# A change to a kernel

A Trainium2 kernel in Tile. Each change is traced through the code before it is run; then its result is given, and at the end why.

## The inputs

From the reference program:

~~~python
D_MODEL = 1024
BATCH = 1
SEQ = 512
DEPTH = 2
HEAD_DIM = 64
RET_HEADS = 8
DIL_HEADS = 8
SB_HEADS = D_MODEL // HEAD_DIM
RET_WIDTH = RET_HEADS * HEAD_DIM
DIL_WIDTH = DIL_HEADS * HEAD_DIM
SB_WIDTH = SB_HEADS * HEAD_DIM
HYB_IN = 4 * RET_WIDTH + 3 * DIL_WIDTH
D_FF = 2816
BLOCK = 128
RET_CHUNK = 128
RET_ROPE_THETA = 10000.0
ROPE_THETA = 500000.0
ROPE_DIM = HEAD_DIM // 4
DILATED_PATTERNS = ((128, 1), (512, 4), (2048, 16))
NORM_EPS = 1e-6
GN_EPS = 1e-5
N_EVEN = (DEPTH + 1) // 2
N_ODD = DEPTH // 2
kernel_name = "hybrid_retention_dilated_stickbreaking_macaron"
_drawn_inputs = setup_inputs
def setup_inputs(seed: int = 0) -> dict:
    key = jax.random.key(seed)
    ks = jax.random.split(key, 16)
    f32 = jnp.float32
    def gain(k, shape):
        return 1.0 + 0.02 * jax.random.normal(k, shape, f32)
    def dense(k, shape, fan_in):
        return jax.random.normal(k, shape, f32) * (fan_in ** -0.5)
    return {
        'x': jax.random.normal(ks[0], (BATCH, SEQ, D_MODEL), f32),
        'ffn1_norm': gain(ks[1], (DEPTH, D_MODEL)),
        'ffn1_w_in': dense(ks[2], (DEPTH, D_MODEL, 2 * D_FF), D_MODEL),
        'ffn1_w_out': dense(ks[3], (DEPTH, D_FF, D_MODEL), D_FF),
        'mix_norm': gain(ks[4], (DEPTH, D_MODEL)),
        'ffn2_norm': gain(ks[5], (DEPTH, D_MODEL)),
        'ffn2_w_in': dense(ks[6], (DEPTH, D_MODEL, 2 * D_FF), D_MODEL),
        'ffn2_w_out': dense(ks[7], (DEPTH, D_FF, D_MODEL), D_FF),
        'hyb_w_in': dense(ks[8], (N_EVEN, D_MODEL, HYB_IN), D_MODEL),
        'ret_gn': gain(ks[9], (N_EVEN, RET_WIDTH)),
        'hyb_w_out': dense(ks[10], (N_EVEN, RET_WIDTH + DIL_WIDTH, D_MODEL), RET_WIDTH + DIL_WIDTH),
        'sb_w_in': dense(ks[11], (N_ODD, D_MODEL, 3 * SB_WIDTH), D_MODEL),
        'sb_w_out': dense(ks[12], (N_ODD, SB_WIDTH, D_MODEL), SB_WIDTH),
        'final_norm': gain(ks[13], (D_MODEL,)),
    }
def setup_inputs(seed=0):
    import zlib
    import numpy as np
    out = dict(_drawn_inputs(seed))
    spreads = {}
    factors = {'ffn1_norm': 4.032, 'ffn2_norm': 5.363, 'ret_gn': 25.967, 'final_norm': 7.548}
    for name, (base, spread) in spreads.items():
        noise = np.random.default_rng([zlib.crc32(name.encode()), seed]).standard_normal(out[name].shape)
        drawn = base * np.exp(spread * noise) if base else spread * noise
        out[name] = __import__('jax').numpy.asarray(drawn.astype(out[name].dtype))
    for name, factor in factors.items():
        out[name] = (out[name] * factor).astype(out[name].dtype)
    return out
~~~

## The kernel

This version passes the check below.

~~~python
from contextlib import ExitStack
import numpy as np
import concourse.bass as bass
import concourse.tile as tile
from concourse import mybir
from concourse._compat import with_exitstack
F32 = mybir.dt.float32
F32R = mybir.dt.float32r
AF = mybir.ActivationFunctionType
ALU = mybir.AluOpType
P = 128
SEQ = 512
D = 1024
DFF = 2816
KC = D // P
FC = DFF // P
NB = SEQ // P
DH = 64
NEG = -1.0e30
NORM_EPS = 1e-6
GN_EPS = 1e-5
@with_exitstack
def trunk(ctx: ExitStack, tc: tile.TileContext, a: dict, out: bass.AP):
    nc = tc.nc
    cpool = ctx.enter_context(tc.tile_pool(name="cpool", bufs=1))
    wraw = ctx.enter_context(tc.tile_pool(name="wraw", bufs=4))
    whl = ctx.enter_context(tc.tile_pool(name="whl", bufs=3))
    dram = ctx.enter_context(tc.tile_pool(name="dram", bufs=1, space=bass.MemoryType.DRAM))
    hpool = ctx.enter_context(tc.tile_pool(name="hpool", bufs=1))
    big = ctx.enter_context(tc.tile_pool(name="big", bufs=1))
    tmp = ctx.enter_context(tc.tile_pool(name="tmp", bufs=1))
    psum = ctx.enter_context(tc.tile_pool(name="psum", bufs=1, space=bass.MemoryType.PSUM))
    SLOTS = {"qk": 4, "v": 4, **{f"o{i}": 1 for i in range(8)}, "sp": 3, "ah": 3, "misc": 1}
    TMPS = {"t": 5, "tp": 2, "r": 1, "r2": 1, "c2": 3, "st": 3, "oo": 2}
    BANK = {"acc": 3, "po": 1, "att": 4}
    count = [0]
    def nm(s):
        count[0] += 1
        return f"{s}_{count[0]}"
    def T(shape=(P, SEQ), dt=F32, tag="t"):
        return tmp.tile(list(shape), dt, tag=tag, name=nm(tag), bufs=TMPS[tag])
    def B(shape, dt, tag):
        return big.tile(list(shape), dt, tag=tag, name=nm(tag), bufs=SLOTS[tag])
    def PS(tag):
        return psum.tile([P, SEQ], F32, tag=tag, name=nm(tag), bufs=BANK[tag])
    def ACC():
        return PS("acc")
    def ATT():
        return PS("att")
    utags = [t for t, n in SLOTS.items() for _ in range(n)]
    def f32(ap):
        return ap.bitcast(F32)
    act = {"set": None, "load": None, "used": []}
    nosync = mybir.DependencyInfo(mybir.DependencyClass.NoSync, mybir.DependencyReason.DATA)
    def act_set(name):
        if act["set"] == name:
            return
        ld = nc.scalar.preload_act_table_set(name)
        for i in act["used"]:
            tc.add_manual_dep(ld.ins, i.name, nosync, reason="table set order")
        act.update(set=name, load=ld.ins, used=[])
    def func(o, i, f, **kw):
        r = nc.scalar.activation(out=o, in_=i, func=f, **kw)
        tc.add_manual_dep(r.ins, act["load"].name, nosync, reason="table set order")
        act["used"].append(r.ins)
        return r
    LNEXP = "natural_log_exp_and_others"
    SILU = "silu_and_others"
    order = {"on": False, "last": None}
    def ordered(r):
        if order["on"] and order["last"] is not None:
            tc.add_manual_dep(r.ins, order["last"].name, nosync, reason="order on TensorE")
        order["last"] = r.ins
        return r
    def mm(*args, **kw):
        return ordered(nc.tensor.matmul(*args, **kw))
    def tr(*args, **kw):
        return ordered(nc.tensor.transpose(*args, **kw))
    def const(name, cols, dt=F32):
        t = cpool.tile([P, cols], F32, tag=name, name=name)
        nc.sync.dma_start(t, a[name])
        return t
    def const_r(name, cols, tag=None):
        t = cpool.tile([P, cols], F32R, tag=tag or name, name=name)
        raw = T((P, cols))
        nc.sync.dma_start(raw, a[name])
        nc.vector.tensor_copy(t, raw)
        return t
    eps_n = cpool.tile([P, 1], F32, tag="eps_n", name="eps_n")
    nc.vector.memset(eps_n, NORM_EPS)
    one = cpool.tile([P, 1], F32, tag="one", name="one")
    nc.vector.memset(one, 1.0)
    lo_eng = [nc.vector]
    def weight(src, cols, pieces=None):
        raw = wraw.tile([P, 1024], F32, tag="wraw", name=nm("wraw"))
        hl = whl.tile([P, 2, 1024], F32R, tag="whl", name=nm("whl"))
        hi, lo = hl[:, 0, :], hl[:, 1, :]
        if pieces is None:
            nc.sync.dma_start(raw[:, :cols], src)
            nc.scalar.copy(out=hi[:, :cols], in_=raw[:, :cols])
            lo_eng[0].tensor_tensor(out=lo[:, :cols], in0=raw[:, :cols], in1=f32(hi[:, :cols]), op=ALU.subtract)
        else:
            for c0, c1, then in pieces:
                nc.sync.dma_start(raw[:, c0:c1], src[:, c0:c1])
                then()
            for c0, c1, _ in pieces:
                nc.scalar.copy(out=hi[:, c0:c1], in_=raw[:, c0:c1])
                nc.vector.tensor_tensor(out=lo[:, c0:c1], in0=raw[:, c0:c1], in1=f32(hi[:, c0:c1]), op=ALU.subtract)
        return hi, lo
    cut = {}
    centred = {}
    def array_unit(key):
        src = a[key[0]]
        for i in key[1:]:
            src = src[i]
        return src
    def centre(key):
        raw = wraw.tile([P, 1024], F32, tag="wraw", name=nm("wraw"))
        nc.sync.dma_start(raw, array_unit(key))
        s = T()[:, :16]
        w = raw.rearrange("p (g d) -> p g d", d=DH)
        nc.vector.tensor_reduce(out=s, in_=w, axis=mybir.AxisListType.X, op=ALU.add)
        nc.vector.scalar_tensor_tensor(out=w, in0=s[:, :, None].to_broadcast([P, 16, DH]), scalar=-1.0 / DH, in1=w,
                                       op0=ALU.mult, op1=ALU.add)
        name = "centred_" + "_".join(map(str, key[1:]))
        centred[key] = dram.tile([P, 1024], F32, tag=name, name=name)
        nc.sync.dma_start(centred[key], raw)
    def cut_ahead(key, cols):
        hi, lo = weight(centred.get(key, array_unit(key)), cols)
        keep = dram.tile([P, 2, cols], F32, tag="cut_" + "_".join(map(str, key)), name="cut_" + "_".join(map(str, key)))
        for i, part in enumerate((hi, lo)):
            nc.sync.dma_start(keep[:, i, :], f32(part[:, :cols]))
        cut[key] = keep
    turns = [0]
    def weight_cut(key, cols):
        turns[0] += 1
        keep = cut[key]
        if turns[0] % 2 == 0:
            hl = whl.tile([P, 2, 1024], F32R, tag="whl", name=nm("whl"))
            nc.sync.dma_start(f32(hl[:, :, :cols]), keep)
            return hl[:, 0, :], hl[:, 1, :]
        hl = [wraw.tile([P, 1024], F32R, tag="wraw", name=nm("wcut")) for _ in range(2)]
        for i in range(2):
            nc.sync.dma_start(f32(hl[i][:, :cols]), keep[:, i, :])
        return hl
    def unit(key, cols):
        if key in cut:
            return weight_cut(key, cols)
        return weight(array_unit(key), cols)
    def mm3(ps, w, col, rhs_hi, rhs_lo, first, last):
        h, l = w
        mm(ps, h[:, col:col + P], rhs_hi, start=first, stop=False)
        mm(ps, h[:, col:col + P], rhs_lo, start=False, stop=False)
        mm(ps, l[:, col:col + P], rhs_hi, start=False, stop=last)
    def split(hi, lo, src):
        nc.scalar.copy(out=hi, in_=src)
        nc.vector.tensor_tensor(out=lo, in0=src, in1=f32(hi), op=ALU.subtract)
    def split_v(hi, lo, src):
        nc.vector.tensor_copy(out=hi, in_=src)
        nc.vector.tensor_tensor(out=lo, in0=src, in1=f32(hi), op=ALU.subtract)
    hh = [hpool.tile([P, 2, SEQ], F32R, tag=f"h{c}", name=f"h{c}") for c in range(KC)]
    def rstd(ps, eps, eps_t, tag="t", n=SEQ):
        act_set(LNEXP)
        l = T()[:, :n]
        func(l, ps, AF.Ln, bias=eps_t)
        r0 = T()[:, :n]
        func(r0, l, AF.Exp, scale=-0.5)
        b = T()[:, :n]
        nc.vector.scalar_tensor_tensor(out=b, in0=ps, scalar=eps, in1=r0, op0=ALU.add, op1=ALU.mult)
        nc.vector.scalar_tensor_tensor(out=b, in0=b, scalar=-0.5, in1=r0, op0=ALU.mult, op1=ALU.mult)
        r = T(tag=tag)[:, :n]
        nc.vector.scalar_tensor_tensor(out=r, in0=b, scalar=1.5, in1=r0, op0=ALU.add, op1=ALU.mult)
        return r
    def norm_h(c, gcol):
        g = gains[:, gcol + c:gcol + c + 1]
        hi, lo = hh[c][:, 0, :], hh[c][:, 1, :]
        nc.scalar.activation(out=hi, in_=x[c], func=AF.Copy, scale=g)
        nc.vector.scalar_tensor_tensor(out=lo, in0=x[c], scalar=g, in1=f32(hi), op0=ALU.mult, op1=ALU.subtract)
    def norm_sum(c, ss, sl=slice(0, SEQ)):
        if c == 0:
            nc.scalar.activation(out=ss[:, sl], in_=x[c][:, sl], func=AF.Square)
        else:
            s = T()[:, sl]
            nc.scalar.activation(out=s, in_=x[c][:, sl], func=AF.Square)
            nc.vector.tensor_add(out=ss[:, sl], in0=ss[:, sl], in1=s)
    def norm_chunk(c, gcol, ss):
        norm_h(c, gcol)
        norm_sum(c, ss)
    def rsqrt(b):
        r0 = T()
        func(r0, b, AF.Ln)
        func(r0, r0, AF.Exp, scale=-0.5)
        nc.vector.tensor_mul(out=b, in0=b, in1=r0)
        nc.vector.scalar_tensor_tensor(out=b, in0=b, scalar=-0.5, in1=r0, op0=ALU.mult, op1=ALU.mult)
        nc.vector.scalar_tensor_tensor(out=b, in0=b, scalar=1.5, in1=r0, op0=ALU.add, op1=ALU.mult)
        return b
    def norm_r(ss, epsr=None):
        ps = PS("po")
        mm(ps, ones_ms, ss, start=True, stop=True)
        r = rstd(ps, NORM_EPS, eps_n, "r")
        if epsr is not None:
            nc.vector.tensor_scalar(out=epsr, in0=ps, scalar1=NORM_EPS, scalar2=GN_EPS, op0=ALU.add, op1=ALU.mult)
        return r
    def norm_start():
        return hpool.tile([P, SEQ], F32, tag="ss", name=nm("ss"))
    def proj_steps(src, ps, w=None):
        w = w or (unit(src, D) if isinstance(src, tuple) else weight(src, D))
        for k in range(KC):
            mm3(ps, w, k * P, hh[k][:, 0, :], hh[k][:, 1, :], k == 0, k == KC - 1)
            yield
    def proj_tile(*args):
        for _ in proj_steps(*args):
            pass
    PIECES = ((0, 8), (8, 7), (15, 7))
    def out_tile(src, ps, us, sl=slice(0, SEQ), then=None):
        for p0, m in PIECES:
            w = weight(src[:, p0 * P:(p0 + m) * P], m * P)
            for j in range(m):
                f = p0 + j
                mm3(ps[:, sl], w, j * P, us[f][:, 0, sl], us[f][:, 1, sl], f == 0, f == FC - 1)
            if p0 == 0 and then:
                then()
    def add_half(d, ps, sl=slice(0, SEQ)):
        nc.vector.scalar_tensor_tensor(out=x[d][:, sl], in0=ps[:, sl], scalar=0.5, in1=x[d][:, sl],
                                       op0=ALU.mult, op1=ALU.add)
    def out_ffn(w_out, us, gcol, ahead=None):
        ss = norm_start()
        act_set(LNEXP)
        for d in range(KC):
            ps = ACC()
            out_tile(w_out[d], ps, us)
            add_half(d, ps)
            norm_chunk(d, gcol, ss)
            if ahead:
                cut_ahead(*ahead.pop(0))
        return ss
    def out_last(w_out, us, gcol):
        ss = norm_start()
        act_set(LNEXP)
        nlast = 2
        for d in range(KC - nlast):
            ps = ACC()
            out_tile(w_out[d], ps, us)
            add_half(d, ps)
            norm_sum(d, ss)
            nc.scalar.activation(out=x[d], in_=x[d], func=AF.Copy, scale=gains[:, gcol + d:gcol + d + 1])
        hw = SEQ // 2
        halves = [slice(h * hw, h * hw + hw) for h in range(2)]
        pr = [PS("po") if h else ATT() for h in range(2)]
        def tile_half(d, h, then):
            ps = ACC()
            out_tile(w_out[d], ps, us, halves[h], then)
            add_half(d, ps, halves[h])
            q = None
            if d < KC - 1:
                norm_sum(d, ss, halves[h])
            else:
                q = T()[:, :hw]
                nc.scalar.activation(out=q, in_=x[d][:, halves[h]], func=AF.Square)
            nc.scalar.activation(out=x[d][:, halves[h]], in_=x[d][:, halves[h]], func=AF.Copy,
                                 scale=gains[:, gcol + d:gcol + d + 1])
            return q
        def mean(h, s, first):
            mm(pr[h][:, :hw], ones_ms, s, start=first, stop=not first)
        def finish(h, q):
            mean(h, q, False)
            r = rstd(pr[h][:, :hw], NORM_EPS, eps_n, "r", hw)
            for c in range(0, KC, 2):
                y = T(tag="tp" if c % 4 == 0 else "c2")
                for i in range(2):
                    nc.vector.tensor_mul(out=y[:, i * hw:i * hw + hw], in0=x[c + i][:, halves[h]], in1=r)
                nc.sync.dma_start(out[h, c // 2], y)
        then = None
        for h in range(2):
            for d in range(KC - nlast, KC):
                if d == KC - 1:
                    then = lambda: mean(h, ss[:, halves[h]], True)
                q = tile_half(d, h, then)
                then = (lambda q=q: finish(0, q)) if (h, d) == (0, KC - 1) else None
        finish(1, q)
    def out_first(wa, chunks):
        for d in range(KC):
            ps = ACC()
            w = unit((wa, d), 640)
            for f in range(5):
                mm3(ps, w, f * P, chunks[f][:, 0, :], chunks[f][:, 1, :], f == 0, f == 4)
                yield
            nc.vector.tensor_add(out=x[d], in0=ps, in1=x[d])
    def out_second(wb, chunks, gcol):
        ss = norm_start()
        for d0 in range(0, KC, 4):
            ws = [unit((wb, d0 // 2 + i), 768) for i in range(2)]
            ps = [ATT() for _ in range(4)]
            for f in ((0, 1), (2,)):
                for i in range(4):
                    for g in f:
                        mm3(ps[i], ws[i // 2], (i % 2) * 384 + g * P, chunks[5 + g][:, 0, :], chunks[5 + g][:, 1, :],
                            g == 0, g == 2)
            for i in range(4):
                nc.vector.tensor_add(out=x[d0 + i], in0=ps[i], in1=x[d0 + i])
                norm_chunk(d0 + i, gcol, ss)
        return ss
    def ffn(r, w_in, first=None, pieces=None, ahead=None, extra={}):
        us = []
        for f in range(FC):
            pg = ACC()
            proj_tile(w_in[f], pg, first if f == 0 else None)
            if f == 0:
                second = weight(w_in[FC], D, pieces)
                rr = r()
                act_set(SILU)
            t1 = T(tag="tp")
            nc.vector.tensor_mul(out=t1, in0=pg, in1=rr)
            s = T()
            func(s, t1, AF.Silu)
            pu = ATT()
            proj_tile(w_in[FC + f], pu, second if f == 0 else None)
            t2 = T(tag="tp")
            nc.vector.tensor_mul(out=t2, in0=pu, in1=rr)
            nc.vector.tensor_mul(out=t2, in0=t2, in1=s)
            u = B((P, 2, SEQ), F32R, utags[f])
            split(u[:, 0, :], u[:, 1, :], t2)
            us.append(u)
            if ahead and f > 1:
                if f in extra:
                    centre(extra[f])
                cut_ahead(*ahead.pop(0))
        return us
    def token_r(r):
        pt = ATT()
        for t in range(NB):
            tr(pt[:, t * P:(t + 1) * P], r[:, t * P:(t + 1) * P], ident)
        rtm = cpool.tile([P, NB], F32, tag="rtm", name=nm("rtm"))
        nc.vector.tensor_copy(rtm, pt.rearrange("p (b c) -> p b c", c=P)[:, :, 0])
        return rtm
    def values(wsrc, rtm, vs):
        w = []
        for g in range(2):
            pv = ACC()
            for k in range(KC):
                if g == 0 and k % 4 == 0:
                    w.append(unit((*wsrc, k // 4), 1024))
                kk = k % 4
                wh, wl = (p[:, kk * 256:kk * 256 + 256] for p in w[k // 4])
                for t in (2 * g, 2 * g + 1):
                    hi, lo = hh[k][:, 0, t * P:(t + 1) * P], hh[k][:, 1, t * P:(t + 1) * P]
                    o = pv[:, (t % 2) * 256:(t % 2) * 256 + 256]
                    mm(o, hi, wh, start=k == 0 and t % 2 == 0, stop=False, skip_group_check=True)
                    mm(o, hi, wl, start=False, stop=False, skip_group_check=True)
                    mm(o, lo, wh, start=False, stop=k == KC - 1, skip_group_check=True)
                yield
            vv = B((P, 2, 4, 2, DH), F32R, "v")
            for t in (2 * g, 2 * g + 1):
                v = vv[:, t % 2]
                src = pv[:, (t % 2) * 256:(t % 2) * 256 + 256].rearrange("p (h d) -> p h d", d=DH)
                rc = rtm[:, t:t + 1]
                nc.scalar.activation(out=v[:, :, 0, :], in_=src, func=AF.Copy, scale=rc)
                nc.vector.scalar_tensor_tensor(out=v[:, :, 1, :], in0=src, scalar=rc, in1=f32(v[:, :, 0, :]),
                                               op0=ALU.mult, op1=ALU.subtract)
                vs.append(v)
    BANKS = ("B0", "C0", "A0", "B1", "C1", "A1")
    PARTS = {"A0": [(0, 0, 0)], "A1": [(1, 0, 0)], "B0": [(0, 1, 0), (0, 3, 384)], "B1": [(1, 1, 0), (1, 3, 384)],
             "C0": [(0, 2, 0)], "C1": [(1, 2, 0)]}
    WIDTH = {b: 256 if b[0] == "C" else SEQ for b in BANKS}
    WHERE = {(e, j): (b, at) for b, ps in PARTS.items() for e, j, at in ps}
    def hl(b, tag):
        return T((P, 2, 256), F32R, "c2") if b[0] == "C" else B((P, 2, SEQ), F32R, tag)
    def size(j):
        return SEQ - j * P
    H0, H1 = slice(0, DH), slice(DH, P)
    HALF = (H0, H1)
    def cut_two(y, scale, tag):
        t = B((P, 2, SEQ), F32R, tag)
        nc.scalar.activation(out=t[:, 0, :], in_=y, func=AF.Copy, scale=scale)
        nc.vector.scalar_tensor_tensor(out=t[:, 1, :], in0=y, scalar=scale, in1=f32(t[:, 0, :]),
                                       op0=ALU.mult, op1=ALU.subtract)
        return t
    def move(to, rows, e, src):
        nc.sync.dma_start(f32(to[rows, e, :]), f32(src[HALF[e]]))
    def pack_k(y, tag):
        s = cut_two(y, 1.0, tag)
        t = B((P, 2, SEQ), F32R, "qk")
        for e in range(2):
            move(t, H0, e, s[:, 0, :])
            move(t, H1, e, s[:, 1, :])
        return t
    qlo = [cpool.tile([P, 2, SEQ], F32R, tag=f"qlo{i}", name=f"qlo{i}") for i in range(2)]
    for l in qlo:
        nc.gpsimd.memset(f32(l[H1, :, :]), 0.0)
    turn = [0]
    def pack_q(y, tag, scale=1.0):
        s = cut_two(y, scale, tag)
        t = B((P, 2, SEQ), F32R, "qk")
        l = qlo[turn[0] % 2]
        turn[0] += 1
        for e in range(2):
            move(t, H0, e, s[:, 0, :])
            move(t, H1, e, s[:, 0, :])
            move(l, H0, e, s[:, 1, :])
        return t, l
    def scores(ps, q, k, e, qs, ks, by_key, first=True, last=True):
        for i, part in enumerate(q):
            st, mv = (k[:, e, ks], part[:, e, qs]) if by_key else (part[:, e, qs], k[:, e, ks])
            mm(ps, st, mv, start=first and i == 0, stop=last and i == 1, skip_group_check=True)
    def attend(v, p, e, banks, o):
        po = PS("po")
        for j in range(NB):
            b, at = WHERE[e, j]
            n = size(j)
            st = v[j][:, 2 * (p % 2) + e, :, :].rearrange("p a d -> p (a d)")
            for c in range(2):
                mm(po[:, SEQ - n:], st, banks[b][:, c, at:at + n], start=j == 0 and c == 0,
                   stop=j == NB - 1 and c == 1, skip_group_check=True)
        t = T()
        rows, oth = slice(e * DH, e * DH + DH), slice(DH - e * DH, 2 * DH - e * DH)
        nc.scalar.copy(out=t[rows, :], in_=po[oth, :])
        nc.vector.tensor_add(out=o[rows, :], in0=po[rows, :], in1=t[rows, :])
    def out_pair(o, outs):
        oo = B((P, 2, SEQ), F32R, f"o{len(outs)}")
        split(oo[:, 0, :], oo[:, 1, :], o)
        outs.append(oo)
    SOON = 60
    def plain_steps(src, rr, pack, to):
        ps = ACC()
        yield from proj_steps(src, ps)
        plain(ps, rr, pack, to)
    def plain(ps, rr, pack, to):
        with tc.high_priority(offset=SOON):
            y = T(tag="tp")
            nc.vector.tensor_mul(out=y, in0=ps, in1=rr)
            to.append(pack(y))
    def rot_steps(src, cs, mask, pack, to):
        ps = ACC()
        yield from proj_steps(src, ps)
        with tc.high_priority(offset=SOON):
            sh = T(tag="tp")
            nc.vector.stream_shuffle(sh, ps, mask)
            t1 = T(tag="tp")
            nc.vector.tensor_mul(out=t1, in0=ps, in1=cs[:, 0, :])
            nc.vector.tensor_tensor(out=sh, in0=sh, in1=cs[:, 1, :], op=ALU.mult)
            nc.vector.tensor_tensor(out=t1, in0=t1, in1=sh, op=ALU.add)
            to.append(pack(t1))
    def table(src, tag):
        cs = B((P, 2, SEQ), F32, tag)
        nc.sync.dma_start(cs.rearrange("p a t -> p (a t)"), src)
        return cs
    sw_r = [(i + 16) % 32 for i in range(32)]
    sw_d = [i + 8 if i < 8 else i - 8 if i < 16 else i for i in range(32)]
    class Flow:
        def __init__(self, steps):
            self.steps = steps
        def run(self, n):
            for _ in range(n):
                if next(self.steps, self) is self:
                    break
        def until(self, got, n):
            while len(got) < n:
                next(self.steps)
    def heads(e):
        return BANKS[3 * e:3 * e + 3]
    def ret_scores(e, q, k, tag):
        banks = {}
        for b in heads(e):
            ps = ATT()
            for _, j, at in PARTS[b]:
                n = size(j)
                scores(ps[:, at:at + n], q, k, e, slice(j * P, SEQ), slice(j * P, j * P + P), True)
            t = banks[b] = hl(b, tag)
            w = WIDTH[b]
            split(t[:, 0, :w], t[:, 1, :w], ps[:, :w])
            for _, j, at in PARTS[b]:
                nc.gpsimd.affine_select(out=t[:, :, at:at + P], in_=f32(t[:, :, at:at + P]), pattern=[[0, 2], [1, P]],
                                        compare_op=ALU.is_ge, fill=0.0, base=0, channel_multiplier=-1)
        return banks
    def ret_norm(p, o, gate, bd, epsr, outs, flow, n):
        sq = T()
        nc.scalar.activation(out=sq, in_=o, func=AF.Square)
        flow.run(n)
        var = ATT()
        mm(var, bd, sq, start=True, stop=True)
        b = T()
        nc.vector.tensor_add(out=b, in0=var, in1=epsr)
        rs = rsqrt(b)
        nc.vector.scalar_tensor_tensor(out=rs, in0=rs, scalar=gains[:, 56 + p:57 + p], in1=gate,
                                       op0=ALU.mult, op1=ALU.mult)
        nc.vector.tensor_mul(out=o, in0=o, in1=rs)
        out_pair(o, outs)
    QPARTS = {"A0": [(0, 3, 0)], "A1": [(1, 3, 0)], "B0": [(0, 2, 0), (0, 0, 384)], "B1": [(1, 2, 0), (1, 0, 384)],
              "C0": [(0, 1, 0)], "C1": [(1, 1, 0)]}
    def dil_scores(e, q, k, dmask):
        rows = {}
        st = T((P, 3, NB), tag="st")
        for b in heads(e):
            ps = ATT()
            s = T()
            for _, i, at in QPARTS[b]:
                n = (i + 1) * P
                scores(ps[:, at:at + n], q, k, e, slice(i * P, n), slice(0, n), False)
            for _, i, at in QPARTS[b]:
                n = (i + 1) * P
                sl = slice(at, at + n)
                nc.vector.tensor_tensor_reduce(out=s[:, sl], in0=ps[:, sl], in1=dmask[:, SEQ - n:], op0=ALU.add,
                                               op1=ALU.min, scale=1.0, scalar=3.0e38, accum_out=st[:, 0, i:i + 1])
                func(s[:, sl], s[:, sl], AF.Exp, bias=st[:, 0, i:i + 1], scale=-1.0, accum_out=st[:, 1, i:i + 1])
                rows[i] = s[:, sl]
        nc.vector.reciprocal(st[:, 2, :], st[:, 1, :])
        for i in range(NB):
            nc.scalar.activation(out=rows[i], in_=rows[i], func=AF.Copy, scale=st[:, 2, i:i + 1])
        return rows
    def dil_turn(e, rows, tag):
        banks = {}
        for b in heads(e):
            pt = ATT()
            for _, j, at in PARTS[b]:
                for i in range(j, NB):
                    tr(pt[:, at + (i - j) * P:at + (i - j + 1) * P], rows[i][:, j * P:j * P + P], ident)
            banks[b] = hl(b, tag)
            w = WIDTH[b]
            split(banks[b][:, 0, :w], banks[b][:, 1, :w], pt[:, :w])
        return banks
    def hybrid(ss, gcol_next):
        order["on"] = True
        gates, held = [], []
        for p in range(4):
            held.append(ACC())
            proj_tile(("hyb_g", p), held[-1])
            if p == 0:
                epsr = hpool.tile([P, SEQ], F32, tag="ss", name=nm("epsr"))
                r = norm_r(ss, epsr)
                continue
            if p == 1:
                rtm = token_r(r)
                rtm2 = cpool.tile([P, NB], F32, tag="rtm2", name="rtm2")
                nc.vector.tensor_mul(out=rtm2, in0=rtm, in1=rtm)
                act_set(SILU)
            for ps in held:
                g = T()
                nc.vector.tensor_mul(out=g, in0=ps, in1=r)
                if len(gates) % 2 == 0:
                    gg = B((P, 2, SEQ), F32, f"o{6 + len(gates) // 2}")
                gates.append(gg[:, len(gates) % 2, :])
                func(gates[-1], g, AF.Silu)
            held = []
        bd = const("bd", P)
        act_set(LNEXP)
        rot_d = table(a["rot_dil"], "misc")
        for i in range(2):
            nc.gpsimd.tensor_tensor(out=rot_d[:, i, :], in0=rot_d[:, i, :], in1=r, op=ALU.mult)
        outs, vs = [], [[] for _ in range(4)]
        q, k = [], []
        def qk(i):
            if i < 4:
                yield from rot_steps(("hyb_rq", i), table(a["rot_q"][i], "o4"), sw_r, lambda y: pack_q(y, "sp"), q)
                yield from rot_steps(("hyb_rk", i), table(a["rot_k"][i], "o5"), sw_r, lambda y: pack_k(y, "ah"), k)
            else:
                yield from rot_steps(("hyb_dq", i - 4), rot_d, sw_d, lambda y: pack_q(y, "sp", -0.125), q)
                yield from rot_steps(("hyb_dk", i - 4), rot_d, sw_d, lambda y: pack_k(y, "ah"), k)
        def stream():
            yield from qk(0)
            yield from values(("hyb_rv", 0), rtm2, vs[0])
            for i in range(1, 8):
                yield from qk(i)
                if i in (2, 4, 6):
                    yield from values(("hyb_rv" if i == 2 else "hyb_dv", (i // 2) % 2), rtm2 if i == 2 else rtm, vs[i // 2])
            yield from out_first("hyb_oa", outs)
        flow = Flow(stream())
        flow.run(26)
        dmask = None
        ready, o = {}, None
        def begin(h):
            nonlocal dmask
            p, e = h // 2, h % 2
            flow.until(k, p + 1)
            if h < 8:
                with tc.high_priority(offset=2 * SOON):
                    ready[h] = ret_scores(e, q[p], k[p], ("ah", "sp")[h % 2])
            else:
                if h == 8:
                    dmask = T(tag="r2")
                    nc.sync.dma_start(dmask, a["dmask"])
                with tc.high_priority(offset=2 * SOON):
                    ready[h] = dil_scores(e, q[p], k[p], dmask)
        begin(0)
        flow.run(27)
        for h in range(16):
            p, e = h // 2, h % 2
            if h >= 8:
                with tc.high_priority(offset=2 * SOON):
                    ready[h] = dil_turn(e, ready[h], ("ah", "sp")[h % 2])
                flow.run(2)
            if h < 15:
                begin(h + 1)
            flow.run(5)
            flow.until(vs[p // 2], NB)
            if e == 0:
                o = T(tag="oo")
            attend(vs[p // 2], p, e, ready.pop(h), o)
            if e == 0:
                flow.run(7 if h < 8 else 5)
            elif h < 8:
                ret_norm(p, o, gates[p], bd, epsr, outs, flow, 6)
            else:
                out_pair(o, outs)
                flow.run(4)
        for _ in flow.steps:
            pass
        ss = out_second("hyb_ob", outs, gcol_next)
        order["on"] = False
        return ss
    def earlier_only(t, e, b):
        for _, _, at in PARTS[b]:
            nc.gpsimd.affine_select(out=t[:, at:at + P], in_=t[:, at:at + P], pattern=[[1, P]], compare_op=ALU.is_gt,
                                    fill=0.0, base=0, channel_multiplier=-1)
    def stick_scores(e, q, k):
        zs, sps, ts = {}, {}, {}
        for b in heads(e):
            wd = WIDTH[b]
            z = zs[b] = ATT()
            for i, (_, j, at) in enumerate(PARTS[b]):
                scores(z[:, at:at + size(j)], q, k, e, slice(j * P, SEQ), slice(j * P, j * P + P), True,
                       first=i == 0, last=False)
            zw = z[:, :wd]
            t = ts[b] = T()[:, :wd]
            nc.scalar.activation(out=t, in_=zw, func=AF.Abs)
            func(t, t, AF.Exp, scale=-1.0)
            func(t, t, AF.Ln, bias=one)
            nc.vector.scalar_tensor_tensor(out=t, in0=zw, scalar=0.0, in1=t, op0=ALU.max, op1=ALU.add)
            earlier_only(t, e, b)
            sps[b] = hl(b, "sp")
            split_v(sps[b][:, 0, :wd], sps[b][:, 1, :wd], t)
        bb, bc, _ = heads(e)
        t1, t2 = ts[bb], ts[bc]
        nc.vector.tensor_tensor(out=t2[:, P:], in0=t2[:, P:], in1=t1[:, 3 * P:], op=ALU.add)
        sps[2] = hl(bc, "sp")
        split(sps[2][:, 0, :], sps[2][:, 1, :], t2)
        nc.vector.tensor_tensor(out=t1[:, P:3 * P], in0=t1[:, P:3 * P], in1=t2, op=ALU.add)
        sps[1] = hl(bb, "sp")
        split(sps[1][:, 0, :3 * P], sps[1][:, 1, :3 * P], t1[:, :3 * P])
        return zs, sps
    def stick_weights(e, zs, sps, tri, nones):
        bb, bc, ba = heads(e)
        adds = {2: [(nones, bb, 3 * P, P), (tri, bc, 0, 2 * P)],
                3: [(tri, bb, 3 * P, P)],
                1: [(nones, 2, 0, 2 * P), (tri, bb, 0, 3 * P)],
                0: [(nones, 1, 0, 3 * P), (tri, ba, 0, SEQ)]}
        banks = {}
        for b in (bc, bb, ba):
            wd = WIDTH[b]
            z = zs[b]
            for _, j, at in PARTS[b]:
                n = size(j)
                for i, (st, sb, s0, m) in enumerate(adds[j]):
                    for c in range(2):
                        mm(z[:, at + n - m:at + n], st, sps[sb][:, c, s0:s0 + m], start=False,
                           stop=i == len(adds[j]) - 1 and c == 1, skip_group_check=True)
            w = T()[:, :wd]
            func(w, z[:, :wd], AF.Exp)
            earlier_only(w, e, b)
            banks[b] = hl(b, "ah")
            split_v(banks[b][:, 0, :wd], banks[b][:, 1, :wd], w)
        return banks
    def stick(ss, gcol_next):
        order["on"] = True
        q0, k0 = ACC(), ACC()
        proj_tile(("sb_q", 0), q0)
        r = norm_r(ss)
        proj_tile(("sb_k", 0), k0)
        rtm = token_r(r)
        r8 = T(tag="r2")
        nc.scalar.mul(out=r8, in_=r, mul=0.125)
        act_set(LNEXP)
        tri = const_r("tri", P, "bd")
        nones = const_r("nones", P)
        outs, vs = [], [[] for _ in range(4)]
        q, k = [], []
        plain(q0, r8, lambda y: pack_q(y, "misc"), q)
        plain(k0, r, lambda y: pack_k(y, "misc"), k)
        def stream():
            yield from values(("sb_v", 0), rtm, vs[0])
            for i in range(1, 8):
                yield from plain_steps(("sb_q", i), r8, lambda y: pack_q(y, "misc"), q)
                yield from plain_steps(("sb_k", i), r, lambda y: pack_k(y, "misc"), k)
                if i in (2, 4, 6):
                    yield from values(("sb_v", i // 2), rtm, vs[i // 2])
            yield from out_first("sb_oa", outs)
        flow = Flow(stream())
        flow.run(19)
        z, o = None, None
        z = stick_scores(0, q[0], k[0])
        flow.run(10)
        for h in range(16):
            p, e = h // 2, h % 2
            banks = stick_weights(e, *z, tri, nones)
            flow.run(2)
            if h < 15:
                n = (h + 1) // 2
                flow.until(k, n + 1)
                z = stick_scores((h + 1) % 2, q[n], k[n])
            flow.run(5)
            flow.until(vs[p // 2], NB)
            if e == 0:
                o = T(tag="oo")
            attend(vs[p // 2], p, e, banks, o)
            if e == 1:
                out_pair(o, outs)
            flow.run(5)
        for _ in flow.steps:
            pass
        ss = out_second("sb_ob", outs, gcol_next)
        order["on"] = False
        return ss
    gains = const("gains", 60)
    x = [hpool.tile([P, SEQ], F32, tag=f"x{c}", name=f"x{c}") for c in range(KC)]
    def load_x(cs):
        for c in cs:
            nc.sync.dma_start(x[c], a["xT"][c])
    first = weight(a["f1_in"][0][0], D, [(0, 512, lambda: load_x(range(0, 3))), (512, 1024, lambda: load_x(range(3, 8)))])
    for c in range(KC):
        norm_h(c, 0)
    ones_ms = cpool.tile([P, P], F32, tag="ones_ms", name="ones_ms")
    ident = cpool.tile([P, P], F32, tag="ident", name="ident")
    def sums():
        nc.sync.dma_start(ones_ms, a["ones_ms"])
        nc.sync.dma_start(ident, a["ident"])
        ss = norm_start()
        for c in range(KC):
            norm_sum(c, ss)
        return norm_r(ss)
    hyb = [(("hyb_g", p), D) for p in range(4)]
    for n in "rd":
        for p in range(4):
            if p % 2 == 0:
                hyb += [((f"hyb_{n}v", p // 2, u), D) for u in range(2)]
            hyb += [((f"hyb_{n}q", p), D), ((f"hyb_{n}k", p), D)]
    rv = [u for u in hyb if u[0][0] == "hyb_rv"]
    hyb = [u for u in hyb if u not in rv] + rv
    sb = []
    for p in range(8):
        sb += [(("sb_q", p), D), (("sb_k", p), D)]
        if p % 2 == 0:
            sb += [(("sb_v", p // 2, u), D) for u in range(2)]
    sb += [(("sb_oa", d), 640) for d in range(8)] + [(("sb_ob", d), 768) for d in range(4)]
    us = ffn(sums, a["f1_in"][0], first, [(c, c + 512, lambda: None) for c in (0, 512)], hyb,
             {2 + 2 * i: u[0] for i, u in enumerate(rv)})
    ss = out_ffn(a["f1_out"][0], us, 8, hyb)
    ss = hybrid(ss, 16)
    half = sb[:18]
    us = ffn(lambda: norm_r(ss), a["f2_in"][0], ahead=half)
    ss = out_ffn(a["f2_out"][0], us, 24)
    half = sb[18:]
    us = ffn(lambda: norm_r(ss), a["f1_in"][1], ahead=half)
    ss = out_ffn(a["f1_out"][1], us, 32)
    ss = stick(ss, 40)
    us = ffn(lambda: norm_r(ss), a["f2_in"][1])
    out_last(a["f2_out"][1], us, 48)
def _constants():
    f = np.float32
    i = np.arange(P)
    c = {}
    c["ones_ms"] = np.full((P, P), 1.0 / D, f)
    c["bd"] = ((i[:, None] // DH == i[None, :] // DH) / DH).astype(f)
    c["ident"] = np.eye(P, dtype=f)
    c["tri"] = np.where(i[:, None] >= i[None, :], f(-1), f(0)).astype(f)
    c["nones"] = np.full((P, P), -1, f)
    t = np.arange(SEQ, dtype=f)
    def angles(half, theta):
        inv = f(1.0) / (f(theta) ** (np.arange(half, dtype=f) / f(half)))
        return t[None, :] * inv[:, None].astype(f)
    ang = angles(32, 10000.0)
    cos, sin = np.cos(ang), np.sin(ang)
    rows_c, rows_s = np.zeros((P, SEQ), f), np.zeros((P, SEQ), f)
    for p in range(P):
        g, j = (p % DH) // 32, p % 32
        rows_c[p] = cos[g * 16 + j % 16]
        rows_s[p] = sin[g * 16 + j % 16] * (-1 if j < 16 else 1)
    lg = np.log1p(-(2.0 ** (-5.0 - np.arange(8))))
    for n, sign, scale in (("rot_q", 1, 1.0), ("rot_k", -1, DH ** -0.5)):
        dec = scale * np.exp(sign * lg[:, None] * np.arange(SEQ)[None, :])
        dec = np.repeat(dec.reshape(4, 2, SEQ), DH, 1)
        c[n] = np.concatenate([rows_c * dec, rows_s * dec], 2).astype(f)
    ang = angles(8, 500000.0)
    cos, sin = np.cos(ang), np.sin(ang)
    rows_c, rows_s = np.ones((P, SEQ), f), np.zeros((P, SEQ), f)
    for p in range(P):
        j = p % DH
        if j < 16:
            rows_c[p] = cos[j % 8]
            rows_s[p] = sin[j % 8] * (-1 if j < 8 else 1)
    c["rot_dil"] = np.concatenate([rows_c, rows_s], 1)
    dist = i[:, None] + (SEQ - P) - np.arange(SEQ)[None, :]
    mult = ((dist <= 128).astype(int) + (dist % 4 == 0) * (dist <= 512) + (dist % 16 == 0) * (dist <= 2048)) * (dist >= 0)
    c["dmask"] = np.where(mult > 0, -np.log(np.maximum(mult, 1)), -NEG).astype(f)
    return {k: np.ascontiguousarray(v, dtype=f) for k, v in c.items()}
def _layout(i):
    def g(n):
        return np.asarray(i[n])
    def cols(w):
        n = w.shape[-1] // P
        return np.ascontiguousarray(w.reshape(KC, P, n, P).transpose(2, 1, 0, 3).reshape(n, P, D))
    def rows(w):
        n = w.shape[0] // P
        return np.ascontiguousarray(w.reshape(n, P, KC, P).transpose(2, 1, 0, 3).reshape(KC, P, n * P))
    def vals(w):
        n = w.shape[1] // 256
        return np.ascontiguousarray(w.reshape(2, 4, P, n, 256).transpose(3, 0, 2, 1, 4).reshape(n, 2, P, 1024))
    o = {"xT": np.ascontiguousarray(g("x")[0].T.reshape(KC, P, SEQ))}
    for n, s in (("f1", "ffn1"), ("f2", "ffn2")):
        w = g(s + "_w_in")
        o[n + "_in"] = np.stack([cols(w[l]) for l in range(2)])
        w = g(s + "_w_out")
        o[n + "_out"] = np.stack([rows(w[l]) for l in range(2)])
    w = g("hyb_w_in")[0]
    e = np.arange(DH)
    half = np.where(e % 32 < 16, (e // 32) * 16 + e % 32, 32 + (e // 32) * 16 + e % 32 - 16)
    perm = (np.arange(8)[:, None] * DH + half[None, :]).reshape(-1)
    o["hyb_rq"] = cols(w[:, :512][:, perm])
    o["hyb_rk"] = cols(w[:, 512:1024][:, perm])
    o["hyb_rv"] = vals(w[:, 1024:1536])
    o["hyb_g"] = cols(w[:, 1536:2048])
    o["hyb_dq"] = cols(w[:, 2048:2560])
    o["hyb_dk"] = cols(w[:, 2560:3072])
    o["hyb_dv"] = vals(w[:, 3072:3584])
    def rows2(w):
        v = w.reshape(8, P, KC, P)
        ra = v[:5].transpose(2, 1, 0, 3).reshape(KC, P, 640)
        rb = v[5:].reshape(3, P, 4, 2, P).transpose(2, 1, 3, 0, 4).reshape(4, P, 768)
        return np.ascontiguousarray(ra), np.ascontiguousarray(rb)
    o["hyb_oa"], o["hyb_ob"] = rows2(g("hyb_w_out")[0])
    w = g("sb_w_in")[0]
    o["sb_q"] = cols(w[:, :1024])
    o["sb_k"] = cols(w[:, 1024:2048])
    o["sb_v"] = vals(w[:, 2048:])
    o["sb_oa"], o["sb_ob"] = rows2(g("sb_w_out")[0])
    def gc(v):
        return v.reshape(-1, P).T
    f1, mx, f2 = g("ffn1_norm"), g("mix_norm"), g("ffn2_norm")
    parts = []
    for l in range(2):
        parts += [gc(f1[l]), gc(mx[l]), gc(f2[l])]
    parts += [gc(g("final_norm")), gc(g("ret_gn")[0])]
    o["gains"] = np.ascontiguousarray(np.concatenate(parts, 1))
    return o
def kernel(**inputs):
    import concourse.bacc as _bacc
    from concourse.bass_utils import run_bass_kernel_spmd as _run
    arrays = {**_layout(inputs), **_constants()}
    nc = _bacc.Bacc("TRN2", target_bir_lowering=False, num_devices=1, dynamic_dma_scratch_size=2048)
    args = {
        n: nc.dram_tensor(n, v.shape, mybir.dt.from_np(v.dtype), kind="ExternalInput").ap()
        for n, v in arrays.items()
    }
    out = nc.dram_tensor("outT", (2, KC // 2, P, SEQ), F32, kind="ExternalOutput").ap()
    with tile.TileContext(nc) as tc:
        trunk(tc, args, out)
    r = _run(nc, [arrays], core_ids=[0])
    got = r.results[0]["outT"].reshape(2, KC // 2, P, 2, SEQ // 2)
    return np.ascontiguousarray(got.transpose(0, 4, 1, 3, 2).reshape(1, SEQ, D))
~~~

## The check

Each version is built for the chip and then run in the instruction-level simulator with its race detector on. The run must end, and the outputs must be finite and agree with the reference within bounds. A version can fail by a data race, a semaphore race, a deadlock, NaN or inf, wrong values, a read of memory that it has not written, or a refusal by the build. The simulator fills memory that was never written with NaN and refuses most reads of bytes that still belong to an earlier tile. Tile gives a tile its slot at its first write; tiles of one tag take their slots in the order in which the code first writes them, while other ready work may be reordered; a deadlock over slots is found when the kernel is built.

## Change 1, to the kernel above

~~~diff
--- before.py
+++ after.py
@@ -196,7 +196,10 @@
         return b
     def norm_r(ss, epsr=None):
         ps = PS("po")
-        mm(ps, ones_ms, ss, start=True, stop=True)
+        hi, lo = T(tag="tp", dt=F32R), T(tag="tp", dt=F32R)
+        split(hi, lo, ss)
+        mm(ps, ones_r, hi, start=True, stop=False)
+        mm(ps, ones_r, lo, start=False, stop=True)
         r = rstd(ps, NORM_EPS, eps_n, "r")
         if epsr is not None:
             nc.vector.tensor_scalar(out=epsr, in0=ps, scalar1=NORM_EPS, scalar2=GN_EPS, op0=ALU.add, op1=ALU.mult)
@@ -473,11 +476,14 @@
                                         compare_op=ALU.is_ge, fill=0.0, base=0, channel_multiplier=-1)
         return banks
     def ret_norm(p, o, gate, bd, epsr, outs, flow, n):
-        sq = T()
+        sq, lo = T(), T(dt=F32R)
         nc.scalar.activation(out=sq, in_=o, func=AF.Square)
+        hi = T(dt=F32R)
+        split(hi, lo, sq)
         flow.run(n)
         var = ATT()
-        mm(var, bd, sq, start=True, stop=True)
+        mm(var, bd, hi, start=True, stop=False)
+        mm(var, bd, lo, start=False, stop=True)
         b = T()
         nc.vector.tensor_add(out=b, in0=var, in1=epsr)
         rs = rsqrt(b)
@@ -541,7 +547,7 @@
                 gates.append(gg[:, len(gates) % 2, :])
                 func(gates[-1], g, AF.Silu)
             held = []
-        bd = const("bd", P)
+        bd = const_r("bd", P)
         act_set(LNEXP)
         rot_d = table(a["rot_dil"], "misc")
         for i in range(2):
@@ -718,10 +724,12 @@
     for c in range(KC):
         norm_h(c, 0)
     ones_ms = cpool.tile([P, P], F32, tag="ones_ms", name="ones_ms")
+    ones_r = cpool.tile([P, P], F32R, tag="ones_r", name="ones_r")
     ident = cpool.tile([P, P], F32, tag="ident", name="ident")
     def sums():
         nc.sync.dma_start(ones_ms, a["ones_ms"])
         nc.sync.dma_start(ident, a["ident"])
+        nc.vector.tensor_copy(ones_r, ones_ms)
         ss = norm_start()
         for c in range(KC):
             norm_sum(c, ss)
~~~

### Trace

1. Hunks in order.
 - `norm_r`: two tiles of tag "tp" in F32R, a `split`, and two matmuls into the "po" bank with `ones_r`, where one F32 matmul stood.
 - `ret_norm`: `sq`, `lo` and `hi` all come from tag "t". There is a `split` before `flow.run(n)` and two matmuls into `var` (an "att" bank).
 - `hybrid`: `bd` becomes `const_r("bd", P)`. It is an F32R tile under cpool tag "bd", with a raw tile of tag "t".
 - Main body: `ones_r`, [128,128] F32R in cpool, is written by `tensor_copy` in `sums`.

2. Who writes `ones_r` before its first read? `sums` does `nc.vector.tensor_copy(ones_r, ones_ms)` after the DMA of `ones_ms` and before `return norm_r(ss)`. The name is bound in `trunk` before `ffn(sums, ...)` runs, and later `norm_r` calls reuse the same tile. The write-before-read question closes on that copy.

3. Space, since cpool grows by 512 B per partition. In bytes:
 - cpool: eps_n 32, one 32, qlo 8192, bd 512, nones 512, gains 256, ones_ms 512, ident 512, rtm 32, rtm2 32, ones_r 512, which makes 11136.
 - wraw 16384; whl 24576.
 - hpool: 32768 + 2048 + 16384 = 51200.
 - big: 23 × 4096 = 94208.
 - tmp: 10240 + 4096 + 2048 + 2048 + 6144 + 192 + 4096 = 28864.
 - The sum is 226368. The Trainium skill gives 224 KiB of active SBUF per partition on trn2, or 229376 bytes. Less the 2048 of `dynamic_dma_scratch_size`, about 227,200 remains, so about 800 bytes are left and the total fits.

4. Values. 1/1024 and 1/64 are powers of two, so the F32R copies of `ones_ms` and `bd` are exact. `hi + lo` carries `ss` or `sq` almost to full fp32. The first matmul has `start=True` and the second `start=False`, so the lo product accumulates on the same columns. Both operands of each new matmul are F32R. The arithmetic raises no objection.

5. `norm_r` slots, tag "tp" with 2 bufs. `split` writes `hi` (ScalarE), then `lo` (VectorE), taking both slots. Both are released after the two matmuls. Who competes? In `ffn`, `t1 = T(tag="tp")` is first written by a multiply that reads `rr`, which `norm_r` produces, so it comes after. In `hybrid`, `norm_r` runs at p == 0, before any `rot_steps`. In `stick` it precedes `plain(q0, ...)`. Earlier "tp" tiles from an `ffn` end at that tile's `split` and depend on nothing in `norm_r`. `epsr` takes tag "ss" (1 buf); its first write, at the end of `norm_r`, needs `ss` released, and the last readers of `ss` are now the two `split` instructions, which precede it. No cycle here.

6. `const_r("bd", P)`: the raw tile takes one "t" slot until the copy, with only the short-lived gate tiles `g` around it. In `stick`, `const_r("tri", P, "bd")` takes the same cpool slot with the same shape and dtype, after the last use of `bd`. That closes.

7. `ret_norm` slots, tag "t" with `TMPS["t"]` = 5. First writes run in this order: `sq` by the Square activation, `hi` by `nc.scalar.copy`, `lo` by the `tensor_tensor`. The `lo` instruction reads `sq` and `hi`, so three slots must be live at the same moment. Before the change `sq` needed one, and afterwards `b` and `r0` needed two.
 First trip, h = 1, p = 0: `begin(2)` ran `ret_scores`, whose SBUF tiles are only "ah"/"sp" and "c2" tiles. `attend` took one "t" tile and releases it after its add. Five slots are therefore available: three for `sq`, `hi`, `lo`, then `b` and `r0`. h = 3 and h = 5 are the same.

8. Last trip, h = 7, p = 3, e = 1. Does something else hold "t" slots? The loop body runs `if h < 15: begin(h + 1)` before `attend`, so `begin(8)` runs, and 8 is not below 8, so it calls `dil_scores(0, q[4], k[4], dmask)`. Inside, `for b in heads(e)` covers B0, C0, A0, and each trip does `s = T()`: three "t" tiles. They are kept as `rows[i] = s[:, sl]` and returned in `ready[8]`. Their last readers are the `tr(..., rows[i][:, j * P:j * P + P], ident)` calls in `dil_turn`, which is called at the top of iteration h = 8, after `ret_norm` of h = 7.
 So at h = 7 three of the five slots are held by rows. `attend` passes one slot through its `t`. Then `sq` takes one of the two left and `hi` the other. `lo` is sixth, with no slot.

9. Can any holder let go before `lo` is written?
 - `sq`: its remaining reader is the subtraction that writes `lo` itself.
 - `hi`: read by that subtraction and by `mm(var, bd, hi, ...)`, so it is not released before the subtraction either.
 - The rows: released only by the transposes of `dil_turn(8)`.
 Could the scheduler move those transposes ahead? `tr` and `mm` both go through `ordered`, and `order["on"]` is True throughout `hybrid`. Each TensorE instruction gets a dependency on the previous one in code order. `mm(var, bd, lo, start=False, stop=True)` is traced before the transposes of `dil_turn(8)`, so they lie behind it in the chain, and it needs `lo`.
 The cycle is: `lo` waits for a slot; the slots wait for the subtraction writing `lo` or for the transposes; the transposes wait for the matmul that reads `lo`.

10. Does `tc.high_priority` in `begin` or `dil_turn` help? It changes priority, not dependencies. Could the `s` tiles of `dil_scores` be first written after `lo`? Tiles of one tag are first written in code order, and `begin(8)` stands before `ret_norm(3, ...)`, so the rows take their slots first. The code before the change stayed within two slots here: `sq`, released by the matmul on `var`, then `b` and `r0`. That matches 3 + 2 = 5 exactly.

11. Remaining places: `out_last` still uses the F32 `ones_ms` and is untouched. `stick` calls no `ret_norm`. PSUM use is unchanged: one "po" bank in `norm_r` and one "att" bank for `var`, each an accumulation group of two matmuls in sequence.

12. Weighing: space, values, writers and the "tp" slots close. The "t" slots in the fourth `ret_norm` need three where two remain, and every release path runs through the blocked write. No schedule avoids this, and the builder meets it while allocating slots, before any simulation. The forecast is a deadlock over the slots of tag "t", found at build.

Verdict before the run: it deadlocks (chance of passing: 4 in 100).

### Result

The version deadlocked.

~~~text
DeadlockException: Deadlock detected!
Tile wcut_672_4516 (needed by I-4518, InstDMACopy from kernel.py::144) is waiting for a slot of tag 'wraw' of pool 'wraw' (bufs=4); all of that tag's slots are held by wcut_600_4109, wcut_601_4110, wcut_646_4324, wcut_647_4325.
Tile t_593_4074 (needed by I-4078, InstTensorTensor from kernel.py::157) is waiting for a slot of tag 't' of pool 'tmp' (bufs=5); all of that tag's slots are held by t_579_4001, t_581_4011, t_583_4017, t_592_4073, t_594_4076.
If the tiles on a line above must be live at the same time, raise bufs= for their tag or give some of them another tag.
  line 861, in kernel: with tile.TileContext(nc) as tc:
~~~

## Trying a fix

Steps 8 and 9 found this: `t_593_4074` is `lo`; its holders are rows `t_579_4001`, `t_581_4011`, `t_583_4017`, then `sq` `t_592_4073` and `hi` `t_594_4076`. The `wraw` line likely follows from it. The repair must need two slots: `lo` overwrites `sq`, adding no other tag's pressure.

~~~diff
--- before.py
+++ after.py
@@ -477,12 +477,12 @@
         return banks
     def ret_norm(p, o, gate, bd, epsr, outs, flow, n):
-        sq, lo = T(), T(dt=F32R)
-        nc.scalar.activation(out=sq, in_=o, func=AF.Square)
+        sq = T(dt=F32R)
+        nc.scalar.activation(out=f32(sq), in_=o, func=AF.Square)
         hi = T(dt=F32R)
-        split(hi, lo, sq)
+        split(hi, sq, f32(sq))
         flow.run(n)
         var = ATT()
         mm(var, bd, hi, start=True, stop=False)
-        mm(var, bd, lo, start=False, stop=True)
+        mm(var, bd, sq, start=False, stop=True)
         b = T()
         nc.vector.tensor_add(out=b, in0=var, in1=epsr)
~~~

Three rows plus `sq` and `hi` make exactly five slots of tag "t". The subtraction reads full fp32 `sq` before replacing it, element for element, with the rounded low part; both matmuls then release the two slots for `b` and `r0`. No space is added. The risks are the F32 view written into an F32R tile, which `qlo` and the DMAs already use, and a fault later in the kernel that the deadlock hid. Chance of passing: 88 in 100.

The patched version was refused by the build.

~~~text
DOES NOT COMPILE: [INTERNAL_ERROR] [NCC_INLA001] Unhandled exception with message: === BIR verification failed ===
Reason: Instruction output is consumed by FP32r matmult I-3413 but is not rounded to FP32r
Instruction: I-3365
Opcode: Activation
Instruction Source: (Activation: I-3365)Source Kernel "kernel:"File "kernel.py",line 480
Output index: 0
Argument AP:
Access Pattern: [[512,128],[1,512]]
Offset: 0
Memory Location: {t_471_3364}@SB<0,203776>(128x2048)#Internal DebugInfo: <t_471_3364||[128, 512]>
[cut]
~~~

### A second try, on top of the first

The first cause was right, and the build now gets past slot allocation to BIR verification; the patch fell short in reusing `sq`. The message says that Activation I-3365, kernel line 480, writes `t_471_3364` without rounding to FP32r, while FP32r matmul I-3413 consumes it. That is the first patch's `f32(sq)` Square: the verifier refuses it although `split` overwrites the tile before the matmul. The message is cut after its `Memory Location` line. So `sq` must be an F32 tile that no matmul reads, and `lo` its own F32R tile outside tag "t". Tag "c2" has three slots of the same 2048 bytes. After `attend` only the next head's C bank holds one, and `flow` takes none; tag "tp", by contrast, is used inside `flow.run(n)`.

~~~diff
--- before.py
+++ after.py
@@ -477,12 +477,12 @@
         return banks
     def ret_norm(p, o, gate, bd, epsr, outs, flow, n):
-        sq = T(dt=F32R)
-        nc.scalar.activation(out=f32(sq), in_=o, func=AF.Square)
+        sq, lo = T(), T(dt=F32R, tag="c2")
+        nc.scalar.activation(out=sq, in_=o, func=AF.Square)
         hi = T(dt=F32R)
-        split(hi, sq, f32(sq))
+        split(hi, lo, sq)
         flow.run(n)
         var = ATT()
         mm(var, bd, hi, start=True, stop=False)
-        mm(var, bd, sq, start=False, stop=True)
+        mm(var, bd, lo, start=False, stop=True)
         b = T()
         nc.vector.tensor_add(out=b, in0=var, in1=epsr)
~~~

Both matmul operands now come from instructions that write F32R tiles, and `sq` feeds only `split`. Tag "t" holds at most three rows, `sq` and `hi`, which is five. Tag "c2" holds at most the finished and the next head's C banks and `lo`, which is three, and the finished one goes with `attend`. No space is added. A second refusal or a numeric fault hidden by the verifier remains the risk. Chance of passing: 90 in 100.

The patched version passed the check.

The run confirms that the new matmuls in `ret_norm` build and give values within the bounds; it was a simulator run, not a run on a chip. The patch cures the fault and keeps the whole change. It gives up some freedom in tag "c2": `lo` now queues with the C banks and keeps its slot until its matmul on `var`. The second try's sentence on the next head's C bank does not hold at h = 7: there `begin(8)` calls `dil_scores`, which takes no tile of tag "c2", so after `attend` no C bank holds a slot, and the count of three is an upper bound.

## Why change 1 failed

The rule is that a tile waits while all slots of its tag are held by tiles that must still live; the limit here is `"t": 5`, and the wait becomes a deadlock because every release lies behind the write that waits. Before the change `sq` alone stood beside the three rows, and its matmul on `var` freed it for `b` and `r0`. The first patch met a second rule: the verifier refuses an Activation that writes, without rounding to FP32r, a tile that an FP32r matmul reads, even where a rounded write replaces its bytes before the matmul. The DMAs and the `memset` of `qlo` that write such tiles through `f32(...)` are not refused, since the kernel that has them passes.

On a chip. The build stops while the instructions are being ordered, so no program exists and nothing reaches a chip.

The trace in hindsight. Steps 7 to 10 decided it, and they hold: the build stops over tag "t", as forecast. The trace did not foresee the second waiting tag, wraw, which is likely a consequence of the blocked TensorE chain. Step 4's values were out of the failing version's reach; the patched version passes with the same space total and the same split, which shows that the space fits, though not the exact total, and that the values stay within the check's bounds. Step 5's count for "tp" agrees with that run too.

To carry over. When a change adds temporaries to a helper in a software-pipelined loop, count the live tiles of that tag at every trip, above all at the phase change where the next head's tiles are already held, and check whether a data dependency or an explicit order, here the one on TensorE, keeps their release behind the blocked write.
